# A change to a kernel

A Trainium2 kernel in raw Bass. Each change is traced through the code before it is run; then its result is given, and at the end why.

## The inputs

From the reference program:

~~~python
D_MODEL = 1024
BATCH = 1
SEQ = 512
DEPTH = 1
N_META = 16
BLOCK_Q = 128
EPS = 1e-6
NEG_INF = -1e30
SSM_WIDTH = D_MODEL // 2
SSM_GROUP = 16
SSM_GROUPS = SSM_WIDTH // SSM_GROUP
SSM_STATE = 64
DT_MIN = 1e-3
DT_MAX = 1e-1
ATT_HEADS = 4
QK_DIM = 64
V_DIM = 2 * QK_DIM
ATT_WIDTH = ATT_HEADS * V_DIM
QK_COLS = ATT_HEADS * 2 * QK_DIM
IN_COLS = SSM_WIDTH + 2 * QK_COLS + ATT_WIDTH + 2 * D_MODEL
SPLITS = (SSM_WIDTH,
          SSM_WIDTH + QK_COLS,
          SSM_WIDTH + 2 * QK_COLS,
          SSM_WIDTH + 2 * QK_COLS + ATT_WIDTH,
          SSM_WIDTH + 2 * QK_COLS + ATT_WIDTH + D_MODEL)
D_FF = ((8 * D_MODEL // 3 + 127) // 128) * 128
CONV_W = 3
DEPTH_2 = 2
GLA_HEADS = 4
GLA_DK = D_MODEL // 2 // GLA_HEADS
GLA_DV = D_MODEL // GLA_HEADS
GLA_GATE_RANK = 16
GLA_TAU = 16.0
GLA_CHUNK = 64
NSA_HEADS = 16
NSA_GROUPS = 4
NSA_HPG = NSA_HEADS // NSA_GROUPS
NSA_HEAD_DIM = D_MODEL // NSA_HEADS
CMP_BLOCK = 32
CMP_STRIDE = 16
CMP_HIDDEN = 256
SLC_BLOCK = 64
def setup_inputs(seed=0):
    out = dict(first_inputs(seed))
    for name, value in second_inputs(seed + 1).items():
        if name != "x":
            out[name + "_2"] = value
    return out
def setup_inputs(seed=0):
    import zlib
    import numpy as np
    out = dict(_drawn_inputs(seed))
    spreads = {}
    factors = {'ssm_a_re': 200.0,
     'ssm_glu_b': 8.0,
     'conv_b': 3.193,
     'gla_norm_g_2': 3.464,
     'nsa_cmp_pe_2': 3.792,
     'ssm_a_im': 10.739,
     'ssm_log_dt': 2.73,
     'ssm_b_re': 11.721,
     'ssm_b_im': 19.061,
     'ssm_c_re': 11.363,
     'ssm_c_im': 14.065}
    for name, (base, spread) in spreads.items():
        noise = np.random.default_rng([zlib.crc32(name.encode()), seed]).standard_normal(out[name].shape)
        drawn = base * np.exp(spread * noise) if base else spread * noise
        out[name] = __import__('jax').numpy.asarray(drawn.astype(out[name].dtype))
    for name, factor in factors.items():
        out[name] = (out[name] * factor).astype(out[name].dtype)
    return out
~~~

## The kernel

This version passes the check below. Parts that the changes do not touch are left out, as marked.

~~~python
# ... lines 1 to 4 stand in the diff
from concourse import mybir
F32 = mybir.dt.float32
I32 = mybir.dt.int32
U32 = mybir.dt.uint32
F32R = mybir.dt.float32r
ALU = mybir.AluOpType
ACT = mybir.ActivationFunctionType
AX = mybir.AxisListType
P = 128
D = 1024
KD = D // P
SEQ = 512
META = 16
T1 = SEQ + META
HALF = T1 // 2
TT = SEQ // P
# ... lines 21 to 24 left out
PAIRS = 16
C8 = 8
NB8 = T1 // C8
# ... lines 28 to 30 left out
GH = 4
NH = 16
# ... lines 33 to 43 left out
def constants():
# ... lines 45 to 90 left out
    def places(d, names):
        at, out = 0, {}
# ... lines 93 to 109 left out
        self.parts, self.target, self.total = [], [], [0] * RING
# ... lines 111 to 138 left out
class Split:
    def __init__(self, W, nc, ws, slabs, sizes, hi_done, lo_done, read_by):
        self.W, self.nc, self.ws, self.slabs, self.sizes = W, nc, ws, slabs, sizes
        self.hi_done, self.lo_done, self.read_by, self.slots = hi_done, lo_done, read_by, ws.shape[1]
    def part(self, q, y):
# ... lines 144 to 149 left out
    def lo(self, dve, q):
        dve.wait_ge(self.hi_done, q + 1)
        self.nc.vector.tensor_tensor(self.part(q, 1), self.W.slot(self.slabs[q])[:, 0:self.sizes[q]],
                                     self.ws[:, q % self.slots, 0, 0:self.sizes[q]], ALU.subtract).then_inc(self.lo_done, 1)
        self.W.retired_by(self.slabs[q], self.lo_done, q + 1)
    def both(self, pe, q, view):
        pe.wait_ge(self.lo_done, q + 1)
        return [view(self.part(q, y)) for y in range(2)]
THREE = ((0, 0), (0, 1), (1, 0))
def slab_view(k, w):
    return lambda s: s[:, 0:k * w].rearrange("p (k w) -> p k w", k=k)
# ... lines 161 to 164 left out
HALVES = ((0, HALF), (HALF, T1))
class Program:
    def __init__(self, nc, A, places1, places2, root):
        self.nc, self.A, self.p1, self.p2, self.root, self.stage_sems = nc, A, places1, places2, root, []
        self.ps = root.enter_context(nc.psum_tensor("ps", [P, 8, 512], F32))
# ... lines 170 to 198 left out
    def sb(self, ctx, name, shape, dt=F32):
        return ctx.enter_context(self.nc.sbuf_tensor(name, shape, dt))
# ... lines 201 to 203 left out
    def fm_slabs(self, w, c0, n, width=256):
# ... lines 205 to 207 left out
    def tm_slabs(self, w, c0=0):
# ... lines 209 to 214 left out
        units = [[None] * 3 for _ in range(NB * EG)]
# ... lines 216 to 235 left out
        A = self.A
# ... lines 237 to 293 left out
    def tm_product(self, pe, slabs, lhsT, done, before=0, bank_free=None):
# ... lines 295 to 346 left out
    def norm_stage(self, tag, tiles, src, dst, dstT, kind, gam, bet, eps, loads=(), to_dram=None, dstT_lo=None):
        nc, ps, W = self.nc, self.ps, self.W
        with self.new_stage() as ctx:
# ... lines 350 to 361 left out
            def _(act):
# ... lines 363 to 377 left out
                for i, (r, t, c0) in enumerate(tiles):
                    for hf in range(2):
                        act.wait_ge(turned, 2 * i + hf + 1)
                        to = dstT[:, 4 * hf:4 * hf + 4, c0:c0 + r]
                        nc.scalar.copy(to if dstT_lo is None else to.bitcast(F32R), banks(2 * i + hf, r)).then_inc(evac, 1)
            @block.vector
            def _(dve):
                def lo_part(i):
                    r, t, c0 = tiles[i]
# ... lines 387 to 448 left out
    def front_stage(self, m):
        nc, ps, W, A, h = self.nc, self.ps, self.W, self.A, self.h
        with self.new_stage() as ctx:
            sb = self.sb
            ident = self.ident
            hT, hlo, qkT, uT, v = m["hT"], m["hlo"], m["qkT"], m["uT"], m["v"]
            h2 = h[:].rearrange("p t d -> p (t d)")[:, 2560:5120]
            ws = sb(ctx, "fr_ws", [P, 2, 2, 2048])
            ar = sb(ctx, "fr_a", [P, 4096])
            y, junk, g1 = ar[:, 0:2048].rearrange("p (a c) -> p a c", a=2), ar[:, 2048:3072], ar[:, 3072:4096]
            E = ar[:, 0:2 * PAIRS * NB8].rearrange("p (a j n) -> p a j n", a=2, n=NB8)
            vp = ar[:, 2112:3136].rearrange("p (a j k) -> p a j k", a=2, j=4)
            tmp = ar[:, 3136:4096]
            VT = sb(ctx, "fr_V", [P, 2, 4, P])
# ... lines 463 to 465 left out
            cpad = tt[:, 512:1536].rearrange("p (a t g c) -> p a t g c", a=2, t=4, g=2)
# ... lines 467 to 476 stand in the diff
            sq = sb(ctx, "fr_sq", [P, 2, T1])
            mean64 = sb(ctx, "fr_mean64", [P, P])
            small = sb(ctx, "fr_small", [P, 128])
            gc, eps, dcol, parity, eye16 = small[:, 0:2], small[:, 2:3], small[:, 3:7], small[:, 7:9], small[:, 9:25]
            ldt, st = small[:, 25:57], small[:, 64:104].rearrange("p (a c) -> p a c", a=5)
# ... lines 482 to 492 stand in the diff
            pv = {n: prm[:, i, :] for i, n in enumerate(names)}
            x_loads = [(self.ident[:], self.const(1, "ident"))] + [(h[:, t, :], A["x"][0, t * P:(t + 1) * P, :]) for t in range(TT)]
            x_loads += [(h[0:META, TT, :], A["meta_tokens"])]
            a_loads = [(an[:, 0], A["ssm_a_re"].rearrange("o (j g) p -> (o j) (g p)", g=2)),
                       (an[:, 1], A["ssm_a_im"].rearrange("o (j g) p -> (o j) (g p)", g=2)),
                       (ldt, A["ssm_log_dt"][0].partition_broadcast(P))]
            c_loads = [(craw[:, 0], A["ssm_c_re"].rearrange("o (t j) c p -> (o j c) t p", t=4)),
                       (craw[:, 1], A["ssm_c_im"].rearrange("o (t j) c p -> (o j c) t p", t=4)),
                       (parity, self.const(1, "parity"))]
            b_loads = [(braw[:, 0], A["ssm_b_re"].rearrange("o (j g) p c -> (o g p) j c", g=2)),
                       (braw[:, 1], A["ssm_b_im"].rearrange("o (j g) p c -> (o g p) j c", g=2)),
                       (dcol, A["ssm_d"].rearrange("o (t j) c -> (o j c) t", t=4)), (eye16, self.const(1, "eye16"))]
            lam_loads = [(lam4[:, i, :], A[n][0].partition_broadcast(P)) for i, n in enumerate(("lam_q1", "lam_k1", "lam_q2", "lam_k2"))]
            m_loads = [(mean64[:], self.const(1, "mean64"))]
# ... lines 507 to 517 stand in the diff
            @block.tensor
            def _(pe):
# ... lines 520 to 525 left out
                for part in range(2):
                    for t in range(4):
                        ins = nc.tensor.transpose(ps[:, 4 + part, t * P:(t + 1) * P], cpad[:, part, t].rearrange("p g c -> p (g c)"), ident[:])
                ins.then_inc(c_turned, 1)
                for i, (r, t, c0) in enumerate(TILES1):
                    pe.wait_ge(normed, i + 1)
                    for k in range(KD):
                        n4 = 2 * i + k // 4
                        if k % 4 == 0 and n4 >= 4:
                            pe.wait_ge(low, n4 - 3)
                        ins = nc.tensor.transpose(ps[:, n4 % 4, (k % 4) * P:(k % 4) * P + r], y[0:r, i % 2, k * P:(k + 1) * P], ident[0:r, 0:r])
# ... lines 537 to 583 stand in the diff
                            pe.wait_ge(y_out, i - 1)
                        elif i:
                            pe.wait_ge(k_out, i)
                        for j in range(4):
                            o = ps[32 * j:32 * j + 32, 6, 0:P]
# ... lines 589 to 637 stand in the diff
                    act.wait_ge(x_in[1 + t], 16)
                    link(nc.scalar.activation(junk[0:r], h[0:r, t, :], ACT.Square, accum_out=st[0:r, 0, t:t + 1]))
                link(nc.scalar.activation(st[:, 1, 0:5], st[:, 0, 0:5], ACT.Ln, bias=eps, scale=1 / D))
                nc.scalar.activation(st[:, 2, 0:5], st[:, 1, 0:5], ACT.Exp, scale=-0.5).then_inc(rs, 1)
                act.wait_ge(lam_sum, 1)
                nc.scalar.activation(lt[:, 2:4], lt[:, 0:2], ACT.Exp).then_inc(lam_exp, 1)
# ... lines 644 to 648 left out
                for part in range(2):
                    for g in range(2):
                        q = slice(64 * g, 64 * g + 64)
                        nc.scalar.copy(Cc[q, part], ps[q, 4 + part, :].rearrange("p (j g c) -> p j g c", j=PAIRS, g=2)[:, :, g, :]).then_inc(c_out, 1)
                for i, (r, t, c0) in enumerate(TILES1):
                    for hf in range(2):
                        n4 = 2 * i + hf
                        act.wait_ge(turned, n4 + 1)
# ... lines 657 to 663 stand in the diff
                        src = ps[:, b:b + 2, 0:HALF]
                        act.wait_ge(proj_done, c + 1)
                    if what == "m":
                        rr = sq[:, i % 2].rearrange("p (a c) -> p a c", a=2)
                        nc.scalar.activation(rr, src, ACT.Ln, bias=eps).then_inc(proj_out, 1)
                        act.wait_ge(proj_out, c + 1)
                        nc.scalar.activation(rr, rr, ACT.Exp, scale=-0.5).then_inc(r_done, 1)
                    elif what == "p":
                        if i < 4:
                            nc.scalar.copy(uT[:, i].rearrange("p (s a n) -> p a n s", s=C8, a=2),
                                           src.rearrange("p a (n s) -> p a n s", s=C8)).then_inc(proj_out, 1)
                        else:
# ... lines 676 to 679 left out
                            nc.scalar.activation(sq[:, i % 2].rearrange("p (a c) -> p a c", a=2), src, ACT.Square).then_inc(sq_done, 1)
                            nc.scalar.activation(qkT[:, i - 4].rearrange("p (a c) -> p a c", a=2), src, ACT.Copy,
                                                 scale=gc[:, (i - 4) // 4:(i - 4) // 4 + 1]).then_inc(proj_out, 1)
# ... lines 683 to 690 stand in the diff
                            act.wait_ge(x_done, i)
                        for part in range(2):
                            nc.scalar.copy(VT[:, part].rearrange("p j c -> p (j c)"), ps[:, 4 + part, :]).then_inc(vt_out, 1)
                    elif what == "k":
                        act.wait_ge(k_done, i + 1)
                        if i == 0:
                            act.wait_ge(zeroed, 4)
# ... lines 698 to 703 stand in the diff
                                             ps[:, 6:8, 0:264].rearrange("p g (j n) -> p g j n", j=4), ACT.Gelu_apprx_tanh).then_inc(y_out, 1)
            @block.gpsimd
            def _(pool):
                nc.gpsimd.memset(eps, EPS).then_inc(zeroed, 1)
# ... lines 708 to 713 stand in the diff
                    pool.wait_ge(r_done, i + 1)
                    nc.gpsimd.tensor_tensor(qkT[:, i], qkT[:, i], sq[:, i % 2], ALU.mult).then_inc(q_out, 1)
                def y_home(i):
                    pool.wait_ge(y_out, i + 1)
                    for t in range(C8):
                        pool.dma_start(self.s5_y[i].rearrange("(g c) t n -> t c g n", c=16)[t],
                                       uT[16 * t:16 * t + 16, i].rearrange("p (g n) -> p g n", g=8)).then_inc(y_stored[i], 16)
                for i in range(4):
                    pool.wait_ge(proj_out, i + 1)
                    pool.dma_start(self.s5_u[i].rearrange("p s n -> p (s n)"), uT[:, i]).then_inc(u_stored, 16)
                    pool.wait_ge(u_stored, 16 * (i + 1))
                    for s in range(C8):
                        pool.dma_start(uT[16 * s:16 * s + 16, i].rearrange("p (g n) -> p g n", g=8),
                                       self.s5_u[i].rearrange("(g c) s n -> s c g n", c=16)[C8 - 1 - s]).then_inc(u_in[i], 16)
                def taps(i):
                    pool.wait_ge(k_out, i + 1)
                    pool.dma_start(self.s5_k[i], Kp[:, i % 2, :]).then_inc(k_stored, 16)
                    pool.wait_ge(k_stored, 16 * (i + 1))
                    if i >= 2:
                        pool.wait_ge(y_done, i - 1)
                    for s in range(C8):
                        pool.dma_start(T[16 * s:16 * s + 16, i % 2], self.s5_k[i].rearrange("(g c) x -> c g x", c=16)[:, :, 16 * s:16 * s + P])\
                            .then_inc(t_in[i], 16)
                normalise(0)
                taps(0)
                normalise(1)
                normalise(2)
# ... lines 741 to 753 stand in the diff
            def _(dve):
                link = Chain(dve, own)
# ... lines 756 to 783 left out
                def low_part(i):
                    r, t, c0 = TILES1[i]
                    for hf in range(2):
# ... lines 787 to 789 left out
                        V.tensor_tensor(hlo[:, q, c0:c0 + r].bitcast(F32R), ps[:, n4 % 4, :].rearrange("p (k c) -> p k c", k=4)[:, :, 0:r],
                                        hT[:, q, c0:c0 + r], ALU.subtract).then_inc(low, 1)
# ... lines 792 to 804 left out
                dve.wait_ge(lam_in, 16 * len(lam_loads))
                for i in range(2):
# ... lines 807 to 810 left out
                    else:
                        ins.then_inc(lam_sum, 1)
                dve.wait_ge(c_in, 16 * len(c_loads))
# ... lines 814 to 821 left out
                dve.wait_ge(g_in, 16)
# ... lines 823 to 834 left out
                dve.wait_ge(lam_exp, 1)
# ... lines 836 to 854 left out
                dve.wait_ge(b_in, 16 * len(b_loads))
                dve.wait_ge(turned, 2 * len(TILES1))
                t256 = tmp[:, 0:256].rearrange("p (j c) -> p j c", c=16)
                product(bb[:, 0], bb[:, 1], over_c(pv["fre"]), over_c(pv["fim"]), braw[:, 0], braw[:, 1], t256)
                dve.wait_ge(zeroed, 4)
                for g in range(2):
                    q = slice(64 * g, 64 * g + 64)
                    link(V.tensor_copy(bpad[q, :, :, g, :], bb[q]))
# ... lines 863 to 866 left out
                for n in (1, 2, 4):
                    a, b, d = ([pw[:, r, x:x + n] for r in range(2)] for x in (1, n, n + 1))
                    b = [pw[:, r, n].unsqueeze(1).broadcast_to([P, n, PAIRS]) for r in range(2)]
                    product(d[0], d[1], a[0], a[1], b[0], b[1], tmp[:, 0:n * PAIRS].rearrange("p (n j) -> p n j", n=n))
                for i in range(4):
                    link(V.tensor_scalar(Dd[:, i, :], eye16, dcol[:, i:i + 1], None, ALU.mult))
# ... lines 873 to 879 stand in the diff
                    t_ = tmp[:, 0:512].rearrange("p (j k c) -> p j k c", j=4, c=16)
                    mul(d_[0], p_[0], b_[0])
                    mul(t_, p_[1], b_[1])
                    link(V.tensor_tensor(d_[0], d_[0], t_, ALU.subtract))
                    mul(d_[1], p_[0], b_[1])
# ... lines 885 to 891 stand in the diff
                        dve.wait_ge(c_out, 4)
                    n = C8 + 1
                    p_ = [pw[:, r, :, 4 * i:4 * i + 4].rearrange("p k j -> p j k").unsqueeze(3).broadcast_to([P, 4, n, 16]) for r in range(2)]
                    c_ = [Cc[:, r, 4 * i:4 * i + 4, :].unsqueeze(2).broadcast_to([P, 4, n, 16]) for r in range(2)]
                    d_ = [R[:, i % 2, r] for r in range(2)]
                    t_ = tmp[:, 0:64 * n].rearrange("p (j k c) -> p j k c", j=4, c=16)
                    mul(d_[0], p_[0], c_[0])
                    mul(t_, p_[1], c_[1])
                    link(V.tensor_tensor(d_[0], d_[0], t_, ALU.add))
                    mul(d_[1], p_[0], c_[1])
# ... lines 902 to 914 stand in the diff
                    link(V.tensor_tensor(zt[:, 0], zt[:, 0], zu[:, 1], ALU.add))
                    link(V.tensor_tensor(zt[:, 1], zt[:, 1], zu[:, 0], ALU.subtract))
                    for r in range(2):
                        for j in range(4):
                            n = slice(NB8 * j, NB8 * j + NB8)
                            V.tensor_tensor_scan(zu[:, r, n], pv["p2"][:, 4 * i + j:4 * i + j + 1].broadcast_to([P, NB8]), zt[:, r, n], 0.0,
                                                 ALU.mult, ALU.add).then_inc(own, 1)
                    link.n += 8
                    dve.wait_ge(own, link.n)
                    mul(zt, zu, e_[0])
                    mul(x3, zu, e_[1])
                    if i >= 2:
                        dve.wait_ge(y_done, i - 1)
# ... lines 928 to 937 stand in the diff
                a = [pv["cs"], pv["sn"]]
                for k, d in enumerate(([pv["ec"], pv["es"]], [pv["lr"], pv["li"]], [E[:, r, :, 1] for r in range(2)])):
# ... lines 940 to 944 left out
                while n < NB8 - 1:
                    w_ = min(n, NB8 - 1 - n)
                    a, d = ([E[:, r, :, x:x + w_] for r in range(2)] for x in (1, n + 1))
# ... lines 948 to 968 stand in the diff
                    sp.dma_start(uT[:, i], self.s5_y[i].rearrange("p t n -> p (t n)")).then_inc(y_in, 16)
                sp.wait_ge(y_in, 16 * 4)
    def diff_attention(self, m):
        nc, ps, W = self.nc, self.ps, self.W
        units = [(hd, i) for hd in range(H1) for i in range(TT + 1)]
        shape = [(META, META, 0)] + [(P, META + P * i, META + P * (i - 1)) for i in range(1, TT + 1)]
        KT = [(META, 0)] + [(P, META + P * t) for t in range(TT)]
        with self.new_stage() as ctx:
# ... lines 977 to 988 left out
            def _(pe):
                for it in range(N + 3):
# ... lines 991 to 1003 left out
                    if 0 <= u < N:
# ... lines 1005 to 1009 left out
                        for b in range(i + 1):
                            n, c0 = KT[b]
# ... lines 1012 to 1015 left out
                    if u >= 0:
# ... lines 1017 to 1021 left out
                        for b in range(i + 1):
                            n, c0 = KT[b]
# ... lines 1024 to 1089 left out
    def mix_stage(self, m):
        nc, ps, W, A, h = self.nc, self.ps, self.W, self.A, self.h
        with self.new_stage() as ctx:
            sb = self.sb
            hT, hlo, yT, oT = m["hT"], m["hlo"], m["uT"], m["oT"]
# ... lines 1095 to 1102 left out
            sq = h[:].rearrange("p t d -> p (t d)")[:, 0:H1 * T1].rearrange("p (a c) -> p a c", a=H1)
# ... lines 1104 to 1112 left out
            at = {x: c for c, x in enumerate(turns)}
# ... lines 1114 to 1116 left out
            KT = [(P, META + P * t, t) for t in range(TT)] + [(META, 0, TT)]
# ... lines 1118 to 1226 left out
            def _(dve):
# ... lines 1228 to 1281 left out
                for q in range(13, 17):
# ... lines 1283 to 1285 left out
                    for x in (range(5 * (q - 14), 5 * (q - 13)) if q >= 14 else ()):
                        n, c0, t = KT[x % 5]
# ... lines 1288 to 1290 left out
                for x in range(15, 20):
                    n, c0, t = KT[x % 5]
# ... lines 1293 to 1298 left out
        nc, ps, W, A, h = self.nc, self.ps, self.W, self.A, self.h
# ... lines 1300 to 1387 left out
    def ffn_down_stage(self, gT):
        nc, ps, W, h = self.nc, self.ps, self.W, self.h
        with self.new_stage() as ctx:
            ws, xs = self.split_buffers(ctx, "fd")
# ... lines 1392 to 1407 left out
    def first_block(self, stop=None):
        A, sb = self.A, self.sb
        with ExitStack() as ctx:
            with ExitStack() as mid:
                flat = self.h[:].rearrange("p t d -> p (t d)")
                m = {"hT": sb(mid, "hT", [P, KD, T1]), "hlo": sb(mid, "hT_lo", [P, KD, T1]), "uT": sb(mid, "uT", [P, 4, T1]),
                     "mlam": sb(mid, "mlam", [P, 1]), "v": flat[:, 0:2560].rearrange("p (b c) -> p b c", b=TT + 1),
                     "oT": flat[:, 2560:2560 + H1 * T1].rearrange("p (a c) -> p a c", a=H1)}
# ... lines 1416 to 1425 left out
            hT, hlo = sb(up, "ffT", [P, KD, T1]), sb(up, "ffT_lo", [P, KD, T1])
# ... lines 1427 to 1434 left out
        nc, ps, W, A = self.nc, self.ps, self.W, self.A
# ... lines 1436 to 1562 left out
        nc, ps, W = self.nc, self.ps, self.W
# ... lines 1564 to 1649 left out
        nc, ps, W, A, h = self.nc, self.ps, self.W, self.A, self.h
# ... lines 1651 to 1708 left out
        nc, ps, W, A, h = self.nc, self.ps, self.W, self.A, self.h
# ... lines 1710 to 1929 left out
                def lo(q):
                    if q >= NQ:
                        return
                    dve.wait_ge(hi_done, q + 1)
                    x = W.slot(slabs[q])
                    if down[q]:
                        ins = V.tensor_tensor(part(q, 1), x, ws[:, q % SPLITS, 0], ALU.subtract)
                    else:
                        o, x0 = (y.rearrange("p (k j w) -> p j k w", k=4, j=2) for y in (part(q, 1), ws[:, q % SPLITS, 0]))
                        ins = V.tensor_tensor(o, x.rearrange("p (j k w) -> p j k w", k=4, j=2), x0, ALU.subtract)
                    ins.then_inc(lo_done, 1)
                    W.retired_by(slabs[q], lo_done, q + 1)
# ... lines 1942 to 2037 left out
        A, sb = self.A, self.sb
# ... lines 2039 to 2074 left out
        sb = self.sb
# ... lines 2076 to 2092 left out
    def nsa_project(self, m):
        nc, ps, W, A = self.nc, self.ps, self.W, self.A
        with self.new_stage() as ctx:
# ... lines 2096 to 2103 left out
            loaded, pr_done, raw_out, sw_done, rope_done, kc_out, dup, paired, own, cosd, g_done, v_done, v_out, hi_done, lo_done = \
# ... lines 2105 to 2118 left out
            def _(pe):
                for it in range(NT + 1):
                    if it < NT:
                        kind, n, i, what = tiles[it]
# ... lines 2123 to 2225 left out
            def _(sp):
                W.send(sp)
                for kv in range(2):
                    sp.wait_ge(kc_out, 2 * kv + 2)
                    for half in range(2):
                        for gp in range(2):
                            for e in range(2):
                                to = m["kpair"][64 * e:64 * e + 64, kv, half].rearrange("p (u g) n -> p g u n", g=2)[:, gp]
# ... lines 2234 to 2242 left out
    def nsa_compress(self, m):
        nc, ps, W, A = self.nc, self.ps, self.W, self.A
        with self.new_stage() as ctx:
# ... lines 2246 to 2255 left out
            loaded, h_done, h_out, rep_done, k_done, k_out, sw_done, v_done, v_out, zeroed, own = self.sems(
# ... lines 2257 to 2339 left out
    def nsa_values_and_compressed(self, m):
        nc, ps, W, A = self.nc, self.ps, self.W, self.A
        with self.new_stage() as ctx:
# ... lines 2343 to 2382 left out
            def _(act):
                for to, frm in loads:
                    act.dma_start(to, frm).then_inc(loaded, 16)
# ... lines 2386 to 2390 left out
                for i in range(TT):
                    act.wait_ge(t_done, i + 1)
                    nc.scalar.copy(pcT[:, i].rearrange("p g q -> p (g q)"), ps[:, i, :]).then_inc(t_out, 1)
                    act.wait_ge(o_done, i + 1)
                    b = 4 + 2 * (i % 2)
                    nc.scalar.copy(m["o"][:, i, :].rearrange("p (a c) -> p a c", a=2), ps[:, b:b + 2, :]).then_inc(o_out, 1)
# ... lines 2397 to 2401 left out
            def _(dve):
# ... lines 2403 to 2406 left out
                for i in range(TT):
# ... lines 2408 to 2419 left out
                    V.tensor_tensor(x, x, st[:, i, 0].unsqueeze(2).broadcast_to([P, NH, NCMP]), ALU.subtract).then_inc(shifted, 1)
                g4 = gates[:].rearrange("p t (h c) -> p t h c", c=3)
                link(V.tensor_tensor(g4[:, :, :, 0], g4[:, :, :, 0], anyb[:].unsqueeze(2).broadcast_to([P, TT, NH]), ALU.mult))
                for i in range(TT):
# ... lines 2424 to 2428 left out
                    V.tensor_tensor(x, x, st[:, i, 2].unsqueeze(2).broadcast_to([P, NH, NCMP]), ALU.mult).then_inc(p_done, 1)
# ... lines 2430 to 2432 left out
    def nsa_attention(self, m):
        nc, ps, W = self.nc, self.ps, self.W
        with self.new_stage() as ctx:
# ... lines 2436 to 2439 left out
            st = sb(ctx, "na_st", [P, 4, 8])
# ... lines 2441 to 2447 stand in the diff
            def _(pe):
                for it in range(N + 2):
                    if it < N:
# ... lines 2451 to 2454 left out
                        for j in range(2):
                            half = (hd + j) % 2
                            r = slice(64 * half, 64 * half + 64)
# ... lines 2458 to 2534 left out
    def nsa_out(self, m):
        nc, ps, W, h = self.nc, self.ps, self.W, self.h
        with self.new_stage() as ctx:
            turned, t_out, split_done, split_used, y_done, y_out, own = self.sems(
                "no", "turned", "t_out", "split_done", "split_used", "y_done", "y_out", "own")
            ws, xs = self.split_buffers(ctx, "no")
# ... lines 2541 to 2568 left out
def build(nc, A, out, places1, places2, stop=None):
# ... lines 2570 to 2588 left out
    arrays, A = {}, {}
# ... lines 2590 to 2594 left out
        A[name] = nc.dram_tensor(f"in_{name}", a.shape, _mybir.dt.from_np(a.dtype), kind="ExternalInput").ap()
# ... lines 2596 to 2599 left out
~~~

## The check

Each version is built for the chip and then run in the instruction-level simulator with its race detector on. The run must end, and the outputs must be finite and agree with the reference within bounds. A version can fail by a data race, a semaphore race, a deadlock, NaN or inf, wrong values, a read of memory that it has not written, or a refusal by the build. The simulator fills memory that was never written with NaN and refuses most reads of bytes that still belong to an earlier tile. The race detector takes semaphore waits and drains, with what follows from them, as order. Queue order serves between TensorE's matmuls and transposes, except in the row-tile case below; on another engine it does not order a compute instruction's write after an earlier compute instruction's read, whatever the distance. It also counts as data races, when nothing orders them, two engines on one PSUM bank and 32-partition quadrant, reads included; two matmuls from different row tiles of one tiling mode into one bank and quadrant; and two Pool instructions in which different Q7 cores both read or both write the same 16 partitions, the cores being counted from each operand's start partition. A wait on an engine's compute instruction covers its earlier compute instructions. Most reads of SBUF or PSUM bytes last written under another tensor's name are refused, padding included.

## Change 1, to the kernel above

~~~diff
--- before.py
+++ after.py
@@ -1,4 +1,5 @@
 from contextlib import ExitStack, contextmanager
+import itertools
 import math
 import numpy as np
 import concourse.bass as bass
@@ -467,10 +468,12 @@
             R = sb(ctx, "fr_R", [P, 2, 2, 4, C8 + 1, 16])
             lam4 = R[:, 1].rearrange("p a j k c -> p (a j k c)")[:, 0:256].rearrange("p (a c) -> p a c", a=4)
             lt = sb(ctx, "fr_lt", [P, 4])
+            xs = sb(ctx, "fr_xs", [P, 528])
+            braw = xs[:, 0:512].rearrange("p (a j c) -> p a j c", a=2, c=16)
             prm = sb(ctx, "fr_prm", [P, 28, PAIRS])
             ki = sb(ctx, "fr_ki", [P, PAIRS], I32)
             pw = sb(ctx, "fr_pw", [P, 2, C8 + 1, PAIRS])
-            braw, bb, Cc = (sb(ctx, n, [P, 2, PAIRS, 16]) for n in ("fr_braw", "fr_bb", "fr_C"))
+            bb, Cc = (sb(ctx, n, [P, 2, PAIRS, 16]) for n in ("fr_bb", "fr_C"))
             bpad = sb(ctx, "fr_bpad", [P, 2, PAIRS, 2, 16])
             Kp = sb(ctx, "fr_K", [P, 2, 240])
             Dd = sb(ctx, "fr_D", [P, 4, 16])
@@ -482,11 +485,11 @@
             an = sq[0:16, 0, 0:256].rearrange("p (a c) -> p a c", a=2)
             x_in, u_in, t_in, y_stored = (self.sems("fr_" + n, *range(c)) for n, c in (("x_in", 6), ("u_in", 4), ("t_in", 4), ("y_stored", 4)))
             (a_in, c_in, b_in, g_in, m_in, lam_in, zeroed, start, a_turned, sin_in, sin_out, padded, c_turned, c_out, rs, normed, turned, evac, low,
-             lam_sum, lam_exp, hi_done, lo_done, proj_done, proj_out, v_read, vt_built, vt_done, vt_out, r_built, k_done, k_out, kd_out, x_done, x_read,
+             lam_sum, lam_exp, hi_done, lo_done, proj_done, proj_out, v_read, vt_built, vt_done, vt_out, r_built, k_done, k_out, x_done, x_out, x_read,
              s_out, y_done, y_out, sq_done, r_done, q_out, u_stored, k_stored, y_in, own, actown) = self.sems(
                 "fr", "a_in", "c_in", "b_in", "g_in", "m_in", "lam_in", "zeroed", "start", "a_turned", "sin_in", "sin_out", "padded", "c_turned",
                 "c_out", "rs", "normed", "turned", "evac", "low", "lam_sum", "lam_exp", "hi_done", "lo_done", "proj_done", "proj_out", "v_read", "vt_built",
-                "vt_done", "vt_out", "r_built", "k_done", "k_out", "kd_out", "x_done", "x_read", "s_out", "y_done", "y_out", "sq_done",
+                "vt_done", "vt_out", "r_built", "k_done", "k_out", "x_done", "x_out", "x_read", "s_out", "y_done", "y_out", "sq_done",
                 "r_done", "q_out", "u_stored", "k_stored", "y_in", "own", "act_own")
             names = ("are", "aim", "ldt", "dt", "th", "mag", "lr", "li", "sn", "sh", "nre", "den", "rden",
                      "fre", "fim", "x", "kf", "r", "q", "p2", "t0", "t1", "at", "cs", "ec", "es")
@@ -507,11 +510,17 @@
             for i, n in enumerate(("q_norm_g", "k_norm_g")):
                 for g in range(2):
                     m_loads.append((gc[64 * g:64 * g + 64, i:i + 1], A[n].rearrange("o d -> d o")))
-            order = [("p", 0), ("p", 1), ("p", 2), ("p", 3), ("p", 4), ("v", 0), ("p", 5), ("m", 0), ("k", 0), ("x", 0), ("p", 6), ("m", 1),
-                     ("v", 1), ("p", 7), ("m", 2), ("k", 1), ("x", 1), ("p", 8), ("m", 3), ("y", 0), ("v", 2), ("p", 9), ("m", 4), ("k", 2),
-                     ("x", 2), ("p", 10), ("m", 5), ("y", 1), ("v", 3), ("p", 11), ("m", 6), ("k", 3), ("x", 3), ("t", 0), ("m", 7), ("y", 2),
-                     ("t", 1), ("t", 2), ("y", 3), ("t", 3), ("t", 4)]
-            turn = {x: i for i, x in enumerate([x for x in order if x[0] in "pmt"])}
+            order = [("p", 0), ("p", 1), ("p", 2), ("p", 3), ("p", 4, ("v", 0)), ("p", 5, ("x", 0)), ("m", 0), ("p", 6, ("k", 0), ("v", 1)),
+                     ("m", 1), ("p", 7, ("x", 1)), ("m", 2), ("p", 8, ("k", 1)), ("m", 3), ("p", 9), ("m", 4), ("p", 10, ("y", 0)), ("m", 5),
+                     ("p", 11, ("v", 2), ("x", 2)), ("m", 6), ("t", 0, ("k", 2)), ("m", 7), ("t", 1, ("y", 1)), ("t", 2, ("v", 3)),
+                     ("t", 3, ("x", 3)), ("t", 4), ("t", 5, ("k", 3)), ("t", 6), ("t", 7, ("y", 2)), ("t", 8), ("t", 9)]
+            steps = {"v": 8, "x": 16, "k": 12, "y": 24}
+            turn = {x[0:2]: i for i, x in enumerate(order)}
+            moves = []
+            for x in order:
+                moves += [q for q in x[2:] if q[0] != "x"] + [x[0:2]]
+                moves += {("p", 5): [("x", 0)], ("p", 9): [("x", 1)], ("t", 0): [("x", 2)], ("t", 4): [("x", 3)]}.get(x[0:2], [])
+            moves += [("y", 3)]
             KT = [(META, 0)] + [(P, META + P * t) for t in range(TT)]
             S = Split(W, nc, ws, self.n_in[0:8], [2048] * 8, hi_done, lo_done, [(proj_done, turn["p", 2 * i + 1] + 1) for i in range(6)])
             block = ctx.enter_context(nc.Block())
@@ -537,47 +546,32 @@
                         if k % 4 == 3:
                             ins.then_inc(turned, 1)
                 pe.wait_ge(low, 2 * len(TILES1))
-                for what, i in order:
-                    if what in "pmt":
-                        c = turn[what, i]
-                        b = 2 * (c % 2)
-                        if c >= 2:
-                            pe.wait_ge(proj_out, c - 1)
-                    if what == "p":
-                        w = S.both(pe, i // 2, slab_view(KD, 256))
-                        for hf, (a, e) in enumerate(HALVES):
-                            for k in range(KD):
-                                for wa, xa in THREE:
-                                    ins = nc.tensor.matmul(ps[:, b + hf, 0:HALF], w[wa][:, k, (i % 2) * P:(i % 2) * P + P],
-                                                           (hT, hlo)[xa][:, k, a:e].bitcast(F32R), start=(k == 0 and wa == xa),
-                                                           stop=(k == KD - 1 and wa == 1))
-                        ins.then_inc(proj_done, 1)
-                    elif what == "m":
-                        if i == 0:
-                            pe.wait_ge(m_in, 16 * len(m_loads))
-                        pe.wait_ge(sq_done, i + 1)
-                        for hf, (a, e) in enumerate(HALVES):
-                            ins = nc.tensor.matmul(ps[:, b + hf, 0:HALF], mean64[:], sq[:, i % 2, a:e], start=True, stop=True)
-                        ins.then_inc(proj_done, 1)
-                    elif what == "t":
-                        n, c0 = KT[i]
-                        for j in range(2):
-                            w = S.both(pe, 6 + j, slab_view(KD, 256))
-                            for k in range(KD):
-                                for xa, wa in THREE:
-                                    ins = nc.tensor.matmul(ps[0:n, b, 256 * j:256 * j + 256], (hT, hlo)[xa][:, k, c0:c0 + n].bitcast(F32R),
-                                                           w[wa][:, k, :], start=(k == 0 and wa == xa), stop=(k == KD - 1 and xa == 1))
-                        ins.then_inc(proj_done, 1)
-                    elif what == "v":
+                def piece(what, i):
+                    U = uT[:, i].rearrange("p (g n) -> p g n", g=8)
+                    if what == "v":
                         pe.wait_ge(vt_built, i + 1)
                         if i == 0:
                             pe.wait_ge(c_out, 4)
                         else:
-                            pe.wait_ge(x_read, i)
+                            pe.wait_ge(x_out, i)
                         for part in range(2):
                             for j in range(4):
                                 ins = nc.tensor.transpose(ps[:, 4 + part, P * j:P * j + P], vp[:, part, j, :], ident[:])
-                        ins.then_inc(vt_done, 1)
+                                if part and j == 3:
+                                    ins.then_inc(vt_done, 1)
+                                yield
+                    elif what == "x":
+                        pe.wait_ge(vt_out, 2 * i + 2)
+                        pe.wait_ge(u_in[i], 16 * C8)
+                        for part in range(2):
+                            for j in range(4):
+                                for g in range(2):
+                                    q = slice(64 * g, 64 * g + 64)
+                                    ins = nc.tensor.matmul(ps[q, 4 + part, NB8 * j:NB8 * j + NB8], VT[:, part, j, q], U[:, 2 * j + g, :],
+                                                           start=True, stop=True)
+                                    if part and j == 3 and g:
+                                        ins.then_inc(x_done, 1)
+                                    yield
                     elif what == "k":
                         pe.wait_ge(r_built, i + 1)
                         if i >= 2:
@@ -589,49 +583,80 @@
                             for part in range(2):
                                 nc.tensor.matmul(o, bpad[:, part, 4 * i + j].rearrange("p g c -> p (g c)"),
                                                  R[:, i % 2, part, j, 0:C8, :].rearrange("p k c -> p (k c)"), start=(part == 0), stop=False)
+                                yield
                             ins = nc.tensor.matmul(o[:, 0:16], ident[:, 32 * j:32 * j + 32], Dd[:, i, :], start=False, stop=True)
-                        ins.then_inc(k_done, 1)
-                    elif what == "x":
-                        pe.wait_ge(vt_out, 2 * i + 2)
-                        pe.wait_ge(u_in[i], 16 * C8)
-                        U = uT[:, i].rearrange("p (g n) -> p g n", g=8)
-                        for part in range(2):
-                            for j in range(4):
-                                for g in range(2):
-                                    q = slice(64 * g, 64 * g + 64)
-                                    ins = nc.tensor.matmul(ps[q, 4 + part, NB8 * j:NB8 * j + NB8], VT[:, part, j, q], U[:, 2 * j + g, :],
-                                                           start=True, stop=True)
-                        ins.then_inc(x_done, 1)
+                            if j == 3:
+                                ins.then_inc(k_done, 1)
+                            yield
                     else:
                         pe.wait_ge(t_in[i], 16 * C8)
                         pe.wait_ge(s_out, i + 1)
                         pe.wait_ge(k_out, min(i + 2, 4))
                         if i:
                             pe.wait_ge(y_out, i)
-                        U = uT[:, i].rearrange("p (g n) -> p g n", g=8)
                         for g8 in range(8):
                             j, g = divmod(g8, 2)
                             q = slice(64 * g, 64 * g + 64)
                             o = ps[:, 6 + g, NB8 * j:NB8 * j + NB8]
                             nc.tensor.matmul(o, T[:, i % 2, g8, :], U[:, g8, :], start=True, stop=False)
+                            yield
                             for part in range(2):
+                                at = 1056 + 528 * (i % 2) + 264 * part + NB8 * j
                                 ins = nc.tensor.matmul(o[:, 1:NB8], R[q, i % 2, part, j, 1:C8 + 1, :].rearrange("p k c -> p (k c)"),
-                                                       h2[q, 1056 + 528 * (i % 2) + 264 * part + NB8 * j:1056 + 528 * (i % 2) + 264 * part + NB8 * j + NB8 - 1],
-                                                       start=False, stop=(part == 1))
-                        ins.then_inc(y_done, 1)
+                                                       h2[q, at:at + NB8 - 1], start=False, stop=(part == 1))
+                                if part and g8 == 7:
+                                    ins.then_inc(y_done, 1)
+                                yield
+                for what, i, *woven in order:
+                    c = turn[what, i]
+                    b = 2 * (c % 2)
+                    if c >= 2:
+                        pe.wait_ge(proj_out, c - 1)
+                    pieces = itertools.chain(*(piece(*x) for x in woven))
+                    total, n_pass, n_step = sum(steps[x[0]] for x in woven), 0, 0
+                    if what == "p":
+                        w = S.both(pe, i // 2, slab_view(KD, 256))
+                        for hf, (a, e) in enumerate(HALVES):
+                            for k in range(KD):
+                                for wa, xa in THREE:
+                                    ins = nc.tensor.matmul(ps[:, b + hf, 0:HALF], w[wa][:, k, (i % 2) * P:(i % 2) * P + P],
+                                                           (hT, hlo)[xa][:, k, a:e].bitcast(F32R), start=(k == 0 and wa == xa),
+                                                           stop=(k == KD - 1 and wa == 1))
+                                    n_pass += 1
+                                    if n_pass == 48:
+                                        ins.then_inc(proj_done, 1)
+                                    while n_step * 48 < total * n_pass:
+                                        next(pieces)
+                                        n_step += 1
+                    elif what == "m":
+                        if i == 0:
+                            pe.wait_ge(m_in, 16 * len(m_loads))
+                        pe.wait_ge(sq_done, i + 1)
+                        for hf, (a, e) in enumerate(HALVES):
+                            ins = nc.tensor.matmul(ps[:, b + hf, 0:HALF], mean64[:], sq[:, i % 2, a:e], start=True, stop=True)
+                        ins.then_inc(proj_done, 1)
+                    else:
+                        j, t = divmod(i, 5)
+                        n, c0 = KT[t]
+                        w = S.both(pe, 6 + j, slab_view(KD, 256))
+                        for k in range(KD):
+                            for xa, wa in THREE:
+                                ins = nc.tensor.matmul(ps[0:n, b, 0:256], (hT, hlo)[xa][:, k, c0:c0 + n].bitcast(F32R),
+                                                       w[wa][:, k, :], start=(k == 0 and wa == xa), stop=(k == KD - 1 and xa == 1))
+                                n_pass += 1
+                                if n_pass == 24:
+                                    ins.then_inc(proj_done, 1)
+                                while n_step * 24 < total * n_pass:
+                                    next(pieces)
+                                    n_step += 1
+                    for _ in pieces:
+                        pass
+                for _ in piece("y", 3):
+                    pass
             @block.scalar
             def _(act):
-                act.dma_start(g1, A["norm1_g"][0].partition_broadcast(P)).then_inc(g_in, 16)
                 for to, frm in a_loads:
                     act.dma_start(to, frm).then_inc(a_in, 16)
-                for to, frm in c_loads:
-                    act.dma_start(to, frm).then_inc(c_in, 16)
-                for to, frm in lam_loads:
-                    act.dma_start(to, frm).then_inc(lam_in, 16)
-                for to, frm in b_loads:
-                    act.dma_start(to, frm).then_inc(b_in, 16)
-                for to, frm in m_loads:
-                    act.dma_start(to, frm).then_inc(m_in, 16)
                 act.wait_ge(zeroed, 4)
                 link = Chain(act, actown)
                 for i, (r, t, c0) in enumerate(TILES1):
@@ -657,7 +682,7 @@
                         nc.scalar.copy(hT[:, 4 * hf:4 * hf + 4, c0:c0 + r].bitcast(F32R),
                                        ps[:, n4 % 4, :].rearrange("p (k c) -> p k c", k=4)[:, :, 0:r]).then_inc(evac, 1)
                 S.hi(act, 1)
-                for what, i in order:
+                for what, i in moves:
                     if what in "pmt":
                         c = turn[what, i]
                         b = 2 * (c % 2)
@@ -683,8 +708,9 @@
                         if i % 2:
                             S.hi(act, i // 2 + 2)
                     elif what == "t":
-                        n, c0 = KT[i]
-                        nc.scalar.copy(v[0:n, i, :], ps[0:n, b, :]).then_inc(proj_out, 1)
+                        j, t = divmod(i, 5)
+                        n, c0 = KT[t]
+                        nc.scalar.copy(v[0:n, t, 256 * j:256 * j + 256], ps[0:n, b, 0:256]).then_inc(proj_out, 1)
                     elif what == "v":
                         act.wait_ge(vt_done, i + 1)
                         if i:
@@ -698,6 +724,11 @@
                         if i >= 2:
                             act.wait_ge(k_stored, 16 * (i - 1))
                         nc.scalar.copy(Kp[:, i % 2, 112:240], ps[:, 6, 0:P]).then_inc(k_out, 1)
+                    elif what == "x":
+                        act.wait_ge(x_done, i + 1)
+                        if i:
+                            act.wait_ge(x_read, i)
+                        nc.scalar.copy(xs[:].rearrange("p (a c) -> p a c", a=2), ps[:, 4:6, 0:264]).then_inc(x_out, 1)
                     elif what == "y":
                         act.wait_ge(y_done, i + 1)
                         nc.scalar.activation(uT[:, i].rearrange("p (j g n) -> p g j n", g=2, j=4),
@@ -708,6 +739,12 @@
                 nc.gpsimd.memset(st[:, 0, :], 0.0).then_inc(zeroed, 1)
                 nc.gpsimd.memset(Kp[:], 0.0).then_inc(zeroed, 1)
                 nc.gpsimd.memset(bpad[:], 0.0).then_inc(zeroed, 1)
+                for to, frm in lam_loads:
+                    pool.dma_start(to, frm).then_inc(lam_in, 16)
+                for to, frm in b_loads:
+                    pool.dma_start(to, frm).then_inc(b_in, 16)
+                for to, frm in m_loads:
+                    pool.dma_start(to, frm).then_inc(m_in, 16)
                 pool.wait_ge(m_in, 16 * len(m_loads))
                 nc.gpsimd.tensor_scalar(gc[:, 0:1], gc[:, 0:1], 0.125, None, ALU.mult).then_inc(start, 1)
                 def normalise(i):
@@ -741,13 +778,13 @@
                 taps(1)
                 normalise(3)
                 normalise(4)
-                taps(2)
                 y_home(0)
                 normalise(5)
                 normalise(6)
+                taps(2)
+                normalise(7)
+                y_home(1)
                 taps(3)
-                y_home(1)
-                normalise(7)
                 y_home(2)
                 y_home(3)
             @block.vector
@@ -873,7 +910,7 @@
                 def build_v(i):
                     if i:
                         dve.wait_ge(vt_done, i)
-                        dve.wait_ge(r_built, i)
+                        dve.wait_ge(r_built, min(i, 2))
                     p_ = [pw[:, r, 0:C8, 4 * i:4 * i + 4].rearrange("p k j -> p j k").unsqueeze(3).broadcast_to([P, 4, C8, 16]) for r in range(2)]
                     b_ = [bb[:, r, 4 * i:4 * i + 4, :].unsqueeze(2).broadcast_to([P, 4, C8, 16]) for r in range(2)]
                     d_ = [vp[:, r].rearrange("p j (k c) -> p j k c", c=16) for r in range(2)]
@@ -885,7 +922,7 @@
                     mul(t_, p_[1], b_[0])
                     V.tensor_tensor(d_[1], d_[1], t_, ALU.add).then_inc(vt_built, 1)
                 def build_r(i):
-                    dve.wait_ge(vt_built, min(i + 1, 4))
+                    dve.wait_ge(vt_built, (1, 2, 3, 4)[i])
                     if i >= 2:
                         dve.wait_ge(y_done, i - 1)
                     if i == 0:
@@ -902,13 +939,13 @@
                     mul(t_, p_[1], c_[0])
                     V.tensor_tensor(d_[1], d_[1], t_, ALU.subtract).then_inc(r_built, 1)
                 def scan(i):
-                    dve.wait_ge(x_done, i + 1)
-                    dve.wait_ge(r_built, min(i + 1, 4))
+                    dve.wait_ge(x_out, i + 1)
+                    dve.wait_ge(r_built, (2, 2, 3, 4)[i])
                     zt, zu = (h2[:, 528 * x:528 * x + 528].rearrange("p (a c) -> p a c", a=2) for x in range(2))
                     s_ = h2[:, 1056 + 528 * (i % 2):1584 + 528 * (i % 2)].rearrange("p (a c) -> p a c", a=2)
                     x3 = tmp[:, 0:528].rearrange("p (a c) -> p a c", a=2)
                     e_ = [E[:, r, 4 * i:4 * i + 4, :].rearrange("p j n -> p (j n)").unsqueeze(1).broadcast_to([P, 2, 264]) for r in range(2)]
-                    X = ps[:, 4:6, 0:264]
+                    X = xs[:].rearrange("p (a c) -> p a c", a=2)
                     mul(zt, X, e_[0])
                     V.tensor_tensor(zu, X, e_[1], ALU.mult).then_inc(x_read, 1)
                     dve.wait_ge(x_read, i + 1)
@@ -928,10 +965,13 @@
                     link(V.tensor_tensor(s_[:, 0], zt[:, 0], x3[:, 1], ALU.subtract))
                     V.tensor_tensor(s_[:, 1], zt[:, 1], x3[:, 0], ALU.add).then_inc(s_out, 1)
                     dve.wait_ge(s_out, i + 1)
+                S.lo(dve, 2)
                 build_v(0)
                 build_r(0)
-                S.lo(dve, 2)
-                dve.wait_ge(r_built, 1)
+                S.lo(dve, 3)
+                build_v(1)
+                build_r(1)
+                dve.wait_ge(r_built, 2)
                 mul(pv["p2"], pv["mag"], pv["mag"])
                 mul(pv["p2"], pv["p2"], pv["p2"])
                 mul(pv["p2"], pv["p2"], pv["p2"])
@@ -948,21 +988,28 @@
                     b = [E[:, r, :, n:n + 1].broadcast_to([P, PAIRS, w_]) for r in range(2)]
                     product(d[0], d[1], a[0], a[1], b[0], b[1], tmp[:, 0:PAIRS * w_].rearrange("p (j n) -> p j n", j=PAIRS))
                     n += w_
-                S.lo(dve, 3)
-                for i in range(4):
-                    if i < 3:
-                        build_v(i + 1)
-                        dve.wait_ge(vt_built, i + 2)
-                    else:
-                        S.lo(dve, 7)
-                    scan(i)
-                    if i < 3:
-                        build_r(i + 1)
-                        S.lo(dve, i + 4)
+                    if n == 32:
+                        S.lo(dve, 4)
+                scan(0)
+                build_v(2)
+                S.lo(dve, 5)
+                dve.wait_ge(vt_built, 3)
+                scan(1)
+                build_r(2)
+                S.lo(dve, 6)
+                build_v(3)
+                dve.wait_ge(vt_built, 4)
+                S.lo(dve, 7)
+                scan(2)
+                build_r(3)
+                scan(3)
             @block.sync
             def _(sp):
                 for n, (to, frm) in enumerate(x_loads):
                     sp.dma_start(to, frm).then_inc(x_in[n], 16)
+                for to, frm in c_loads:
+                    sp.dma_start(to, frm).then_inc(c_in, 16)
+                sp.dma_start(g1, A["norm1_g"][0].partition_broadcast(P)).then_inc(g_in, 16)
                 W.send(sp)
                 for i in range(4):
                     sp.wait_ge(y_stored[i], 16 * C8)
@@ -2441,7 +2488,7 @@
             causal = sb(ctx, "na_causal", [P, P])
             loaded, s_done, maxed, exped, t_done, t_out, o_done, o_out, own = self.sems(
                 "na", "loaded", "s_done", "maxed", "exped", "t_done", "t_out", "o_done", "o_out", "own")
-            units = [(hd, i) for i in range(TT) for hd in range(NH)]
+            units = [(hd, i) for hd in range(NH) for i in (0, 3, 1, 2)]
             N = len(units)
             block = ctx.enter_context(nc.Block())
             @block.tensor
~~~

### Trace

1. Hunks, in order.
- `itertools` imported.
- `fr_xs` [P, 528] added; `braw` becomes a view of its first 512 columns.
- Semaphore `kd_out` leaves and `x_out` enters, at the same place in both lists.
- `order` carries woven pieces; `steps` and the Scalar order `moves` are new, and `turn` is redefined; "t" becomes ten units of 256 columns.
- TensorE: `piece` generators woven into the passes (banks 4 to 7 between 0 to 3).
- Scalar: c, g1, lam, b and m loads move to Sync and Pool; "x" copies banks 4:6 to `xs`.
- Pool: `taps(2)`, `taps(3)` move later.
- Vector: waits in `build_v` and `scan` change (`build_r`'s is rewritten with the same values); `scan` reads `xs`; the order of S.lo changes.
- `nsa_attention`: `units` becomes head-major with i in (0, 3, 1, 2).

2. Do generator counts match `steps`? v yields 2*4 = 8; x yields 2*4*2 = 16; k yields 4*(2+1) = 12; y yields 8*(1+2) = 24. For p6, total is 12+8 = 20: after pass 1, `n_step * 48 < 20` emits one; after pass 48, 20 have been emitted. For t7, 24 pieces over 24 passes is one each. `next` never runs past the end, and the trailing loop exhausts the generator. `ins` in `piece` is its own local, so `proj_done` is put on the projection matmul at passes 48 and 24.

3. Projection banks: c runs p0..p3 = 0..3, p4 = 4, p5 = 5, m0 = 6, p6 = 7, ..., p10 = 15, p11 = 17, t0 = 19, t9 = 29. `pe.wait_ge(proj_out, c - 1)` covers the copy of c-2 from the same pair. `moves` keeps these entries in order, one `proj_out` each. A "t" writes `ps[0:n, b, 0:256]`, and Scalar reads the same area into `v[0:n, t, 256*j:...]`; i = 0, 4, 5, 9 give (j,t) = (0,0), (0,4), (1,0), (1,4), covering all 512 columns. Slabs 6 and 7 are read in turn.

4. Banks 4 and 5. Could v1 overwrite x0 before it is read? v(i) waits `x_out` i, set by Scalar's copy of `ps[:, 4:6, 0:264]`. x(i) waits `vt_out` 2i+2, so both VT copies are out. Vector no longer reads these banks. v0 waits `c_out` 4. Scalar's VT copy waits `x_done` i before overwriting VT. Each bank access is ordered.

5. Banks 6 and 7. TensorE order is k0, k1, y0, k2, y1, k3, y2, y3. k1 waits `k_out` 1; y0 waits `k_out` 2; k2 waits `y_out` 1; y1 waits `k_out` 3 and `y_out` 1; k3 waits `y_out` 2; y2 waits `k_out` 4. Interleaved projections are in other banks, so a start flag there clears no bits here: the Trainium skill's page on PSUM confines a zero region to one bank and the written quadrants. In y, row tile 64g writes only bank 6+g.

6. Who writes `xs` before `scan`? The x matmuls fill columns 66*j to 66*j+65 on both 64-partition halves, hence all 264 columns of both banks; Scalar copies all 528. The earlier `braw` bytes, by DMA, are read by Vector's `product` before `vt_built` 1; that leads through `vt_done`, `vt_out` and `x_done` to the first copy. Later copies wait `x_read` i, carried by the second of the two readers. Both names are one tensor. Space grows by 2112 - 2048 = 64 bytes.

7. Shared `tmp` on Vector. `build_v(3)` waits only `r_built` 2, though build_r(2) has just read `tmp` for `r_built` 3. Is that a write after an unordered read? The first `mul(d_[0], ...)` writes `vp`, which build_r(2) does not touch; v2's reads of it are covered by `vt_done` 3. The next `mul(t_, ...)` follows the wait of that first chained instruction, and a wait covers earlier instructions of the engine. The body of `mul` is left out; its mixing with `link.n` shows the chain. Among the other edges: build_v(1) waits `r_built` 1; build_v(2) follows scan(0)'s `s_out`; scan(1) follows `vt_built` 3; scan(2) follows `vt_built` 4; build_r(2) and build_r(3) follow `s_out`; scan(3) waits `r_built` 4. The two R slots wait `y_done` 1 and 2.

8. Weight halves. S.hi runs for 2 at p1, 3 at p3, 4 at p5, 5 at p7, 6 at p9, 7 at p11. S.lo(2) now comes ahead of build_v(0) and needs only p1. S.lo(3) precedes p6's need. S.lo(4) runs where n == 32: the list 1, 2, 4, 8, 16, 32, 64, 65 hits it if n starts at 1, as the initial `E[:, r, :, 1]` implies; the line is left out. It waits on p5, whose copy needs x0's TensorE steps only, not scan(0). S.lo(5) precedes p10, S.lo(6) precedes t0, S.lo(7) precedes t5.

9. Deadlock, early trips. p4's v0 needs build_v(0); Scalar copies VT, then p4. p5's x0 needs `u_in[0]`, from Pool's first loop after `proj_out` 1. Scalar: p5, x0, m0, k0, v1, p6. p6's v1 needs `x_out` 1, already ahead of it. build_v(1) needs `vt_done` 1. Pool's normalise(0) and taps(0) need m0 and k0. None depends on a later item.

10. Middle and end. p10's y0 needs `s_out` 1, taps(0) and `k_out` 2, all earlier. scan(1) needs x1's copy after p9; build_r(2) then needs `y_done` 1 from p10, which needs S.lo(5), already run. p11's v2 needs `vt_built` 3 and `x_out` 2. S.lo(7) needs p11's copy, which needs normalise(5) at most; that follows y_home(0), fed by y0. t0's k2 needs `r_built` 3; x2 then frees scan(2). t1's y1 needs `s_out` 2 and `k_out` 3. x3 waits `x_read` 3. t5's k3 needs build_r(3), which needs `y_done` 2. Pool's taps(2) needs `k_out` 3 and `y_done` 1; normalise(7) needs m7; y_home(1) needs y1; taps(3) needs k3; y2 and y3 follow. The graph drains.

11. Moved loads. Destinations stay the same, except that `braw` now lies in `fr_xs`, and are waited through `lam_in`, `b_in`, `m_in`, `c_in` and `g_in` at full counts. On Pool they follow memsets of other bytes, and Pool's `gc` scaling still waits `m_in`. `lam4` in R[:, 1] is read before build_r(1). The loads cast nothing, and plain DMAs are legal from Sync and Pool.

12. `nsa_attention` keeps 64 distinct units. Does a row-tile clash arise now that adjacent units share hd? The halves depend on hd and j; reuse of a bank depends on waits in left-out lines, as does any code assuming i order. The printed lines show no dependence on the old order, so this remains a residual risk.

13. Weighing: the riskiest new access is Scalar's write of `xs` over the bytes scan reads, closed by `act.wait_ge(x_read, i)`, with `pe.wait_ge(x_out, i)` closing banks 4 and 5. No fault is met in printed lines; the reordered attention units are the main uncertainty. The forecast is a pass.

Verdict before the run: it passes the check (chance of passing: 77 in 100).

### Result

The version passed the check. It also gave the right result on a Trainium2 chip.

## Why change 1 passed

A near version deadlocked:

~~~text
DeadlockException: Deadlock detected!
simulate(): machine quiescent with 7 timeline(s) still parked — deadlock:
  Core 0: PL waits for ACT, ACT waits for PL.
  Core 0: PL is stuck at I-1581 (DMACopy, kernel.py:766): fr_k_out (Sem156) is 2 and must be >= 3. ACT I-1449 (TensorCopy, kernel.py:725) would add 1, but comes 9 instructions after I-1438, where ACT is stuck; 1 more instruction would add to it.
  Core 0: ACT is stuck at I-1438 (Activation, kernel.py:705): fr_q_out (Sem165) is 5 and must be >= 6. PL I-1602 (TensorTensor, kernel.py:751) would add 1, but comes 18 instructions after I-1581, where PL is stuck; 2 more instructions would add to it.
[cut]
~~~

From that version to this one (the hunks that bear on the fault; 3 others are left out):

~~~diff
--- before.py
+++ after.py
@@ -637,17 +637,17 @@
                         ins.then_inc(proj_done, 1)
                     else:
-                        n, c0 = KT[i]
-                        for j in range(2):
-                            w = S.both(pe, 6 + j, slab_view(KD, 256))
-                            for k in range(KD):
-                                for xa, wa in THREE:
-                                    ins = nc.tensor.matmul(ps[0:n, b, 256 * j:256 * j + 256], (hT, hlo)[xa][:, k, c0:c0 + n].bitcast(F32R),
-                                                           w[wa][:, k, :], start=(k == 0 and wa == xa), stop=(k == KD - 1 and xa == 1))
-                                    n_pass += 1
-                                    if n_pass == 48:
-                                        ins.then_inc(proj_done, 1)
-                                    while n_step * 48 < total * n_pass:
-                                        next(pieces)
-                                        n_step += 1
+                        j, t = divmod(i, 5)
+                        n, c0 = KT[t]
+                        w = S.both(pe, 6 + j, slab_view(KD, 256))
+                        for k in range(KD):
+                            for xa, wa in THREE:
+                                ins = nc.tensor.matmul(ps[0:n, b, 0:256], (hT, hlo)[xa][:, k, c0:c0 + n].bitcast(F32R),
+                                                       w[wa][:, k, :], start=(k == 0 and wa == xa), stop=(k == KD - 1 and xa == 1))
+                                n_pass += 1
+                                if n_pass == 24:
+                                    ins.then_inc(proj_done, 1)
+                                while n_step * 24 < total * n_pass:
+                                    next(pieces)
+                                    n_step += 1
                     for _ in pieces:
                         pass
@@ -778,11 +779,11 @@
                 normalise(3)
                 normalise(4)
-                taps(2)
                 y_home(0)
                 normalise(5)
                 normalise(6)
+                taps(2)
+                normalise(7)
+                y_home(1)
                 taps(3)
-                y_home(1)
-                normalise(7)
                 y_home(2)
                 y_home(3)
@@ -999,7 +1000,7 @@
                 build_v(3)
                 dve.wait_ge(vt_built, 4)
+                S.lo(dve, 7)
                 scan(2)
                 build_r(3)
-                S.lo(dve, 7)
                 scan(3)
             @block.sync
~~~

The place most likely to break was the cycle between Pool's in-order queue and Scalar's. Scalar's `moves` put `("p", 11)` ahead of `("m", 6)` and `("k", 2)`. The Square of p11 refills `sq[:, i % 2]`, a slot that `normalise(5)` still reads. So it needs `q_out` at 6; that wait's line is left out, and the message supplies it. `taps(2)` starts with `pool.wait_ge(k_out, i + 1)`, that is 3, which only k2's copy gives.

The near version put `taps(2)` before `normalise(5)`. The message shows Pool at I-1581 with `fr_k_out` 2 of 3, and likely p11's Square at I-1438 with `fr_q_out` 5 of 6. Each increment lies behind the other's wait.

Here Pool runs `y_home(0)`, `normalise(5)`, `normalise(6)`, then `taps(2)`. Their needs, y0, m5 and m6, all precede k2 on Scalar, and `normalise(7)` waits for m7, after k2.

The near version likely held a second cycle (not run alone). Its t0 used slab 7, `S.lo(dve, 7)` followed `scan(2)`, and `scan(2)` waits for x2's copy, which Scalar issues after t0. Splitting "t" and moving `S.lo(dve, 7)` ahead of `scan(2)` removes it. The deciding rule is the code's queue orders plus the message.

The trace in hindsight. The forecast was right. Step 10 decided it: p11's copy "needs normalise(5) at most; that follows y_home(0), fed by y0". That is the edge the near version broke, though the step never states that `taps(2)` must come after `normalise(5)` because k2 follows p11 on Scalar. The last step ranked the `xs` write as riskiest instead of this queue order. Step 7 (the body of `mul`), step 8 (the start of n), step 10 (the `q_out` wait) and step 12 (the attention waits) rested on left-out lines. The pass settles these doubts for the checker, and the chip result was also right.

To carry over. When pieces are rewoven across in-order engine queues, check for each blocking wait on one queue that its producer does not itself wait on something queued behind that wait. Here that meant following `k_out` and `q_out` between Pool and Scalar through the reuse of the two `sq` slots.
